# A change to a kernel

A Trainium2 kernel in Tile. Each change is traced through the code before it is run; then its result is given, and at the end why.

## The inputs

From the reference program:

~~~python
D_MODEL = 1024
BATCH = 1
SEQ = 512
DEPTH = 2
CHUNK = 64
Q_BLOCK = 128
CONV_DIM = D_MODEL // 2
CONV_WIDTH = 3
HG_HEADS = 4
HG_DK = 128
HG_DV = (D_MODEL // 2) // HG_HEADS
HG_FDIM = HG_HEADS * HG_DK
HG_WIDTH = HG_HEADS * HG_DV
SB_HEADS = 16
SB_HEAD_DIM = D_MODEL // SB_HEADS
SB_WIDTH = SB_HEADS * SB_HEAD_DIM
D_FF = 4 * D_MODEL
N_EVEN = (DEPTH + 1) // 2
N_ODD = DEPTH // 2
AB_IN = 3 * CONV_DIM + 2 * HG_FDIM + 2 * HG_WIDTH
AB_MIX = CONV_DIM + HG_WIDTH
AB_SPLITS = [CONV_DIM, 2 * CONV_DIM, 3 * CONV_DIM,
             3 * CONV_DIM + HG_FDIM, 3 * CONV_DIM + 2 * HG_FDIM,
             3 * CONV_DIM + 2 * HG_FDIM + HG_WIDTH]
EPS = 1e-6
kernel_name = "hybrid_chunk_causal_conv_hgrn2_stickbreak"
_drawn_inputs = setup_inputs
def setup_inputs(seed: int = 0) -> dict:
    key = jax.random.key(seed)
    ks = jax.random.split(key, 20)
    nrm = lambda k, shape, s: jax.random.normal(k, shape, jnp.float32) * s
    gain = lambda k, shape: 1.0 + 0.02 * jax.random.normal(k, shape, jnp.float32)
    return {
        "x": nrm(ks[0], (BATCH, SEQ, D_MODEL), 1.0),
        "c": nrm(ks[1], (BATCH, D_MODEL), 1.0),
        "ada_w": nrm(ks[2], (DEPTH, D_MODEL, 6 * D_MODEL), 0.5 * D_MODEL ** -0.5),
        "ada_b": nrm(ks[3], (DEPTH, 6 * D_MODEL), 0.02),
        "norm_mix": gain(ks[4], (DEPTH, D_MODEL)),
        "norm_mlp": gain(ks[5], (DEPTH, D_MODEL)),
        "w_in_ab": nrm(ks[6], (N_EVEN, D_MODEL, AB_IN), D_MODEL ** -0.5),
        "conv_w": nrm(ks[7], (N_EVEN, CONV_WIDTH, CONV_DIM), CONV_WIDTH ** -0.5),
        "hg_norm": gain(ks[8], (N_EVEN, HG_WIDTH)),
        "lb_logits": nrm(ks[9], (DEPTH + 1, HG_FDIM), 0.1),
        "w_out_ab": nrm(ks[10], (N_EVEN, AB_MIX, D_MODEL), AB_MIX ** -0.5),
        "w_qkv": nrm(ks[11], (N_ODD, D_MODEL, 3 * SB_WIDTH), D_MODEL ** -0.5),
        "q_norm": gain(ks[12], (N_ODD, SB_HEAD_DIM)),
        "k_norm": gain(ks[13], (N_ODD, SB_HEAD_DIM)),
        "w_out_c": nrm(ks[14], (N_ODD, SB_WIDTH, D_MODEL), SB_WIDTH ** -0.5),
        "mlp_w1": nrm(ks[15], (DEPTH, D_MODEL, D_FF), D_MODEL ** -0.5),
        "mlp_w2": nrm(ks[16], (DEPTH, D_FF, D_MODEL), D_FF ** -0.5),
    }
def setup_inputs(seed=0):
    import zlib
    import numpy as np
    out = dict(_drawn_inputs(seed))
    spreads = {}
    factors = {'norm_mix': 4.766,
     'norm_mlp': 25.162,
     'hg_norm': 178.758,
     'lb_logits': 7.009,
     'q_norm': 200.0,
     'k_norm': 200.0,
     'w_qkv': 8.0,
     'w_out_c': 8.0}
    for name, (base, spread) in spreads.items():
        noise = np.random.default_rng([zlib.crc32(name.encode()), seed]).standard_normal(out[name].shape)
        drawn = base * np.exp(spread * noise) if base else spread * noise
        out[name] = __import__('jax').numpy.asarray(drawn.astype(out[name].dtype))
    for name, factor in factors.items():
        out[name] = (out[name] * factor).astype(out[name].dtype)
    return out
~~~

## The kernel

This version passes the check below. Parts that the changes do not touch are left out, as marked.

~~~python
import heapq
import math
import numpy as np
import concourse.bass as bass
from concourse import mybir
F32 = mybir.dt.float32
F32R = mybir.dt.float32r
PAT = mybir.dt.bfloat16
BF16 = mybir.dt.bfloat16
I32 = mybir.dt.int32
U8 = mybir.dt.uint8
AF = mybir.ActivationFunctionType
ALU = mybir.AluOpType
PSUM = bass.MemoryType.PSUM
P = 128
T = 512
NT = 8
EPS = 1e-6
RK = -1024.0 / 27.0
RN = -2.0
# ... lines 21 to 31 stand in the diff
    c[:, C_ID:C_ID + P] = np.eye(P)
    c[:, C_O32:C_O32 + 32] = 1.0 / 128
    for j in range(2):
        c[64 * j:64 * j + 64, C_HS + 16 * j:C_HS + 16 * j + 16] = 1.0 / 64
        c[j:4:2, C_SEL4 + 64 * j:C_SEL4 + 64 * j + 64] = 1.0
    for g in range(4):
        c[32 * g, C_SEL + g * P:C_SEL + g * P + 64] = 1.0
        c[32 * g + 16, C_SEL + g * P + 64:C_SEL + (g + 1) * P] = 1.0
    s = np.arange(P)[:, None]
    t = np.arange(P)[None, :]
    for i in range(7):
        m = 1 << i
        full = (s // (2 * m) == t // (2 * m)) & (s % (2 * m) < m)
        c[:, C_LVL + 64 * i:C_LVL + 64 * (i + 1)] = full[:, np.arange(P) % (2 * m) >= m]
    return c
class Handle:
    def __init__(self, ring=None, t=None):
        self.ring, self.t, self.root, self.birth = ring, t, self, None
        self.writer, self.readers, self.users, self.end = None, [], 0, 0.0
    def parts(self, n=2):
        return [Part(self) for _ in range(n)]
# ... lines 53 to 58 left out
class Ring:
    def __init__(self, make, n):
        self.make, self.slots, self.at, self.gate = make, [None] * n, 0, None
    def new(self):
        return Handle(self)
# ... lines 64 to 67 left out
class Graph:
# ... lines 69 to 71 left out
    def op(self, eng, dur, fn, r=(), w=(), prio=1, at=-9.0, lat=None, after=()):
        o = Op(eng, dur, fn, prio, at, self.LAT if lat is None else lat)
        deps = list(after)
        for h in r:
            if h.writer is not None:
                deps.append(h.writer)
        for h in w:
            deps += h.readers
            if h.writer is not None:
                deps.append(h.writer)
            elif h.root.birth is not None:
                deps.append(h.root.birth)
            elif h.root.ring is not None:
                o.births.append(h.root)
                h.root.birth = o
        for h in r:
            h.readers.append(o)
# ... lines 89 to 94 left out
        self.ops.append(o)
        return o
    def wait(self, o, deps):
        for d in dict.fromkeys(deps):
            if d is not o:
                d.succ.append(o)
# ... lines 101 to 117 left out
    def run(self):
        free, cands, left = self.free, {}, len(self.ops)
        for i, o in enumerate(self.ops):
            o.seq = i
            if not o.pending:
                cands.setdefault(o.eng, []).append(o)
        while left:
# ... lines 125 to 147 left out
            for d in o.succ:
                d.ready = max(d.ready, end + (o.lat if d.eng != o.eng else self.SELF if o.eng != "PE" else 0.0))
                d.pending -= 1
                if not d.pending:
                    cands.setdefault(d.eng, []).append(d)
# ... lines 153 to 157 left out
def trunk(tc, x_d, c_d, rep_d, small_d, const_d, ada_d, ws_d, win_d, wv_d, woab_d, w1_d, w2_d, wqk_d, wvc_d, woc_d, out_d):
# ... lines 159 to 167 left out
    x = [base.tile([P, T], F32, name=f"x{i}", tag=f"x{i}") for i in range(NT)]
# ... lines 169 to 183 left out
    H = halves()
    TN = 2.0
    FULL = slice(0, 512)
# ... lines 187 to 190 left out
    def split_w(raw, of=None):
        new = lambda n, tag: of[0].tile([P, 1024], F32R, name=n, tag=tag) if of else wp.tile([P, 1024], F32R, name=n, tag=n, bufs=4)
        hi, lo = [new(n, of and of[1 + i]) for i, n in enumerate(("whi", "wlo"))]
# ... lines 194 to 196 left out
    def load_w(src, of=None):
# ... lines 198 to 203 left out
    def ks(k):
        return slice(k * P, (k + 1) * P)
    def split(t_, hi, lo, sl=FULL):
        act.copy(hi[:, sl], t_[:, sl])
        dve.tensor_tensor(lo[:, sl], t_[:, sl], hi[:, sl].bitcast(F32), op=ALU.subtract)
    def rsqrt(ms, m, c, y):
        dve.tensor_scalar(m, ms, EPS, None, op0=ALU.add)
        rsqrt_of(m, c, y)
    def rsqrt_of(m, c, y):
        dve.tensor_scalar(y.bitcast(I32), m.bitcast(I32), -0.5, 1597463007.0, op0=ALU.mult, op1=ALU.add)
        dve.tensor_tensor(c, y, y, op=ALU.mult)
        dve.tensor_tensor(c, c, m, op=ALU.mult)
        dve.scalar_tensor_tensor(c, c, -10.0 / 3, c, op0=ALU.add, op1=ALU.mult)
        dve.scalar_tensor_tensor(y, c, 5.0, y, op0=ALU.add, op1=ALU.mult)
        dve.tensor_tensor(c, y, y, op=ALU.mult)
        dve.tensor_tensor(c, c, m, op=ALU.mult)
        dve.scalar_tensor_tensor(y, c, -64.0 / 3, y, op0=ALU.add, op1=ALU.mult)
# ... lines 221 to 226 left out
        act.activation(y, a, AF.Exp, scale=-0.5, bias=ls_b)
        rsqrt_step(ms, a, y)
    def rsqrt_step(ms, a, y):
        dve.scalar_tensor_tensor(a, ms, EPS, y, op0=ALU.add, op1=ALU.mult)
        dve.tensor_tensor(a, a, y, op=ALU.mult)
        dve.scalar_tensor_tensor(y, a, -3.0, y, op0=ALU.add, op1=ALU.mult)
    def log_exp_tables():
        tc.keep_in_program_order(act.preload_act_table_set("natural_log_exp_and_others"))
    adap_s = ExitStack()
    adap = pool("adap", stack=adap_s)
    mx_s = ExitStack()
    mp = pool("mix", stack=mx_s)
    mps_s = ExitStack()
    mps = pool("mps", PSUM, mps_s)
    def acc():
        return mps.tile([P, T], F32, name="acc", tag="acc", bufs=4)
    def lv():
        return mps.tile([P, T], F32, name="lv", tag="lv", bufs=2)
# ... lines 245 to 251 stand in the diff
    start_s.enter_context(tc.manual_schedule(engines={mybir.EngineType.PE, mybir.EngineType.DVE, mybir.EngineType.Activation,
                                                      mybir.EngineType.SP}))
    dve.memset(eps_b, LS * EPS)
    dve.memset(ls_b, 0.5 * math.log(LS))
    dve.memset(ones, 1.0 / 1024)
    zeros = mp.tile([P, 256], BF16, name="zeros")
    dve.memset(zeros, 0.0)
    log_exp_tables()
    c8 = mp.tile([8, P], F32, name="c8")
    s8 = mp.tile([P, P], F32, name="s8", tag="T256")
    rep8 = mp.tile([P, 1024], F32, name="rep8", tag="Ft")
    dve.memset(s8, 0.0)
    pool_e.memset(rep8, 0.0)
    lg = [small[:, S_LB + 4 * r:S_LB + 4 * r + 4] for r in range(3)]
    mx, ex, rs = lb[:, 8:12], base.tile([P, 12], F32, name="lbe"), lb[:, 4:8]
    gain = adap.tile([P, 32], F32, name="gain")
    adb = adap.tile([P, 96], F32, name="adb")
    def prepare_columns():
        dve.tensor_scalar(gain, small[:, S_NMIX:S_NMIX + 32], 1.0 / RN, None, op0=ALU.mult)
        dve.tensor_copy(adb, small[:, S_ADAB:S_ADAB + 96])
        for l in range(2):
            for v in (SCALE1, SCALE2):
                c = adb[:, l * 48 + v * 8:l * 48 + v * 8 + 8]
                dve.tensor_scalar(c, c, 1.0, None, op0=ALU.add)
# ... lines 276 to 280 left out
    def lower_bound_end():
        dve.tensor_tensor(rs, ex[:, 0:4], ex[:, 4:8], op=ALU.add)
        dve.tensor_tensor(rs, rs, ex[:, 8:12], op=ALU.add)
        dve.reciprocal(rs, rs)
        dve.tensor_tensor(lb[:, 0:4], ex[:, 0:4], rs, op=ALU.mult)
        dve.tensor_scalar(lb[:, 4:8], lb[:, 0:4], -1.0, 1.0, op0=ALU.mult, op1=ALU.add)
# ... lines 287 to 292 left out
    def ada_dot(l, v, f, raw):
        scr = adap.tile([P, 1024], BF16, name="ascr", tag="ascr", bufs=1)
        col = l * 48 + v * 8 + f
        dve.tensor_tensor_reduce(out=scr, in0=raw, in1=cb, scale=1.0, scalar=0.0, op0=ALU.mult, op1=ALU.add,
# ... lines 297 to 299 left out
    def ada_done(l, v, f0, f1):
        c0, c1 = l * 48 + v * 8 + f0, l * 48 + v * 8 + f1
        if v in (SCALE1, SCALE2):
# ... lines 303 to 305 left out
            dve.tensor_tensor(gsc[:, o0:o1], modr[:, c0:c1], adb[:, c0:c1], op=ALU.add)
            dve.tensor_tensor(gsc[:, o0:o1], gsc[:, o0:o1], gain[:, g + f0:g + f1], op=ALU.mult)
        else:
            dve.tensor_tensor(modc[:, c0:c1], modr[:, c0:c1], adb[:, c0:c1], op=ALU.add)
# ... lines 310 to 313 left out
    for l, v in ((0, GATE1), (0, SCALE2), (0, SHIFT2), (0, GATE2), (1, SCALE1), (1, SHIFT1), (1, GATE1), (1, SCALE2),
                 (1, SHIFT2), (1, GATE2)):
        for f in range(8):
            todo.append((l, v, f))
    def background(n):
        for _ in range(min(n, len(todo))):
# ... lines 320 to 323 left out
    hT = [None] * NT
    def new_h():
        for i in range(NT):
            hT[i] = (base.tile([P, T], F32R, name=f"hh{i}", tag=f"hh{i}"), base.tile([P, T], F32R, name=f"hl{i}", tag=f"hl{i}"))
    def h_tile(i, y, sl, l, which, ysl):
# ... lines 329 to 332 left out
        act.activation(hT[i][0][:, sl], t_[:, sl], AF.Identity, bias=sh)
        dve.scalar_tensor_tensor(hT[i][1][:, sl], t_[:, sl], sh, hT[i][0][:, sl].bitcast(F32), op0=ALU.add, op1=ALU.subtract)
    class Norm:
# ... lines 336 to 338 left out
        def add(self, o, sl):
            hs = [h for h in H if sl.start <= h.start < sl.stop]
            if o not in self.direct and not self.begun.intersection(h.start for h in hs):
# ... lines 342 to 344 left out
                act.activation(self.acc[:, sl], x[o][:, sl], AF.Square)
                return
            q = base.tile([P, T], F32, name="nsq", tag="nsq", bufs=2)
            act.activation(q[:, sl], x[o][:, sl], AF.Square)
# ... lines 349 to 351 left out
            else:
                dve.tensor_tensor(self.acc[:, sl], self.acc[:, sl], q[:, sl], op=ALU.add)
        def finish(self, ps, hf):
            sl = H[hf]
            parts = [self.acc] + [self.sq[o, sl.start] for o in self.direct]
            for i, q in enumerate(parts):
                pe.matmul(ps, ones, q[:, sl], start=(i == 0), stop=(i == len(parts) - 1))
            a = base.tile([P, 256], F32, name="na", tag="na")
            y = base.tile([P, 256], F32, name="ny", tag="ny", bufs=2)
            rsqrt_act(ps, a, y)
            for i in range(NT):
                h_tile(i, y, sl, self.l, self.which, slice(0, 256))
    def x_add(o, ps, sl, l, v):
        dve.scalar_tensor_tensor(x[o][:, sl], ps, mcol(l, v, o), x[o][:, sl], op0=ALU.mult, op1=ALU.add)
    new_h()
    def start():
        S = Graph(0.1, SP=1.65, ACT=1.9, DVE=0.95)
        H_ = Handle
        def on(eng, us, fn, r=(), w=(), prio=0, **kw):
            return S.op(eng, us, fn, r, w, prio, **kw)
        def on_dve(n, *a, **kw):
            return on("DVE", dve_us(n), *a, **kw)
        def on_act(n, *a, psum=False, column=False, **kw):
# ... lines 375 to 384 stand in the diff
        nts = Ring(lambda k: base.tile([P, T], F32, name="nt", tag="nt", bufs=2), 2)
        ews, ws = {}, {}
        def load_e(v, f):
            h = ews[v, f] = er[v].new()
            loads.append(load(1.46, lambda: h.t, ada_d[0, v, f], h))
        def load_s(f, src=None):
            h = ws[f] = raws.new()
            loads.append(load(1.46, lambda: h.t, ws_d[f] if src is None else src, h))
        for what in ORDER0.split():
            if what == "c":
                loads.append(load(0.05, c8, c_d, hc))
            elif what == "r":
# ... lines 397 to 404 stand in the diff
                load_e(SCALE1 if what[0] == "a" else SHIFT1, int(what[1]))
        load_s(8, wv_d[0])
        loads.append(load(0.46, cons, const_d[:, :C_KEEP], H_()))
        order = [on("PE", us, lambda: pe.matmul(sacc[5][:, :256], zeros[:, :P], zeros, start=True, stop=True), (), (), 9, at=t0)
                 for t0, us, n in WARM for _ in range(n)]
        on_act(128, lambda: act.activation(s8[0:8], c8, AF.Exp, scale=-1.0), (hc,), (hs8,), -1)
        on("DVE", 1.3, lambda: (dve.tensor_scalar(s8[0:8], s8[0:8], 1.0, None, op0=ALU.add), dve.reciprocal(s8[0:8], s8[0:8]),
                                dve.tensor_tensor(s8[0:8], s8[0:8], c8, op=ALU.mult)), (hc,), (hs8,), -1)
        hcb, hps = H_().parts(), [H_() for _ in range(8)]
        for j in range(2):
            on("PE", 1.3 - 0.45 * j, lambda j=j: [pe.matmul(sacc[j][:, ks(k)], rep8[:, ks(4 * j + k)], s8, start=(k == 0), stop=(k == 3),
                                                  skip_group_check=True) for k in range(4)], (hs8, hrep), (hps[j],))
            if j == 0:
                on_act(T, lambda: act.copy(cb[:, :T], sacc[0]), (hps[0],), (hcb[0],), psum=True, at=CB0)
            else:
                on_dve(T, lambda: dve.tensor_copy(cb[:, T:], sacc[1]), (hps[1],), (hcb[1],))
        hcol = H_()
        on_dve(300, prepare_columns, (hsm,), (hcol,), 3)
        hlb = H_()
        on("DVE", 0.6, lower_bound, (hsm,), (hlb,), 3, at=30.0)
# ... lines 425 to 452 stand in the diff
        for hf, sl in enumerate(H):
            on_act(256, lambda hf=hf, sl=sl: act.activation(a0[:, sl], msp[hf], AF.Ln, scale=LS, bias=eps_b), (hm[hf],), (ha[hf],),
                   psum=True, column=True)
            on_act(256, lambda sl=sl: act.activation(y0[:, sl], a0[:, sl], AF.Exp, scale=-0.5, bias=ls_b), (ha[hf],), (hy[hf],),
                   column=True)
            on_dve(1140, lambda hf=hf, sl=sl: rsqrt_step(msp[hf], a0[:, sl], y0[:, sl]), (hm[hf],), (ha[hf], hy[hf]),
                   hf)
        for k in range(NT):
            hsc, hsh = H_(), H_()
            for v, h in ((SCALE1, hsc), (SHIFT1, hsh)):
                e = ews[v, k]
                on_dve(1024, lambda v=v, e=e, k=k: ada_dot(0, v, k, e.t), (e, *hcb), (h,), 1)
            on_dve(8, lambda k=k: dve.scalar_tensor_tensor(gsc[:, k:k + 1], modr[:, 8 + k:9 + k], adb[:, 8 + k:9 + k], gain[:, k:k + 1],
                                                           op0=ALU.add, op1=ALU.mult), (hcol,), (hsc,), -1)
            on_dve(8, lambda k=k: dve.tensor_tensor(modc[:, k:k + 1], modr[:, k:k + 1], adb[:, k:k + 1], op=ALU.add), (hcol,), (hsh,), -1)
            t_, hh_, hl_ = nts.new(), [H_() for _ in range(2)], [H_() for _ in range(2)]
            tp_ = t_.parts()
            cuts = [(hf, sl, (hf,)) for hf, sl in enumerate(H)] if k < NHALF else [(0, FULL, (0, 1))]
            for hf, sl, fs in cuts:
# ... lines 472 to 478 stand in the diff
                hT[k][1], t_.t, modc[:, k:k + 1], hT[k][0].bitcast(F32), op0=ALU.add, op1=ALU.subtract),
                (hsh, *tp_, *hh_), hl_, 0)
            w = weights_of(S, on_act, on_dve, ws[k], whis.new(), wlos.new())
            for n, (wi, hi_) in enumerate(((0, 0), (1, 0), (0, 1))):
                h = hl_ if hi_ else hh_
# ... lines 484 to 492 stand in the diff
                order.append(on("PE", 0.64, lambda k=k, j=j, w=w: [pe.matmul(
                    sacc[j], w[wi].t[:, ks(j)], hT[k][hi_], start=False, stop=(hi_ == 1), skip_group_check=True)
                    for wi, hi_ in ((0, 0), (1, 0), (0, 1))], (*w, *hh_, *hl_), (hps[j],), 1))
        wv0 = weights_of(S, on_act, on_dve, ws[8], whis.new(), wlos.new())
        S.chain(order)
        S.chain(loads)
        S.run()
        return wv0[0].t, wv0[1].t
    def weights_of(S, on_act, on_dve, raw, hi, lo):
        on_act(1024, lambda: act.copy(hi.t, raw.t), (raw,), (hi,), 1)
        on_dve(1024, lambda: dve.tensor_tensor(lo.t, raw.t, hi.t.bitcast(F32), op=ALU.subtract), (raw, hi), (lo,), 1)
        return hi, lo
    wv0 = start()
    start_s.close()
    late_constants()
    order_s = ExitStack()
    order_s.enter_context(tc.manual_schedule(engines={mybir.EngineType.PE}))
    clk, heap, count = [0.0], [], [0]
    def later(delay, fn):
# ... lines 512 to 533 left out
    def do_hf(ps, F_, j, h):
        act.activation(F_[:, j], ps, AF.Sigmoid)
        dve.tensor_scalar(F_[:, j], F_[:, j], lb[:, 4 + h:5 + h], lb[:, h:h + 1], op0=ALU.mult, op1=ALU.add)
# ... lines 537 to 540 left out
    act.copy(Qt[:, 0], sacc[0])
    dve.tensor_copy(Qt[:, 1], sacc[1])
    for j in range(2):
        do_hf(sacc[2 + j], Ft, j, j)
    F2 = mp.tile([P, 2, T], F32, name="F2", tag="F2")
    Q2 = mp.tile([P, 2, T], F32, name="Q2", tag="Q2")
    for j in range(2):
        do_hf(sacc[4 + j], F2, j, 2 + j)
    for j in range(2):
        act.copy(Q2[:, j], sacc[6 + j])
    vt = [mp.tile([P, T], F32, name=f"vt{t}", tag=f"vt{t}") for t in range(4)]
    def v_g():
        vps = [acc() for _ in range(4)]
        w = wv0
        for c in range(4):
            for kk in range(2):
                k = 2 * c + kk
                for t in range(4):
                    wc = slice(kk * T, (kk + 1) * T)
                    hh, hl = hT[k][0][:, ks(t)], hT[k][1][:, ks(t)]
                    pe.matmul(vps[t], hh, w[0][:, wc], start=(k == 0), stop=False)
                    pe.matmul(vps[t], hh, w[1][:, wc], start=False, stop=False)
                    pe.matmul(vps[t], hl, w[0][:, wc], start=False, stop=(k == NT - 1))
# ... lines 564 to 569 left out
    def lin(i, use, *args):
        ps = acc()
        w = load_w(win_d[i])
        for k in range(NT):
            mm3(ps, w, ks(k), hT[k], FULL, k == 0, k == NT - 1)
# ... lines 575 to 577 left out
    def hgrn_pair(hp, F_, Q_):
# ... lines 579 to 582 left out
        dve.tensor_scalar(k1, f1, -1.0, 1.0, op0=ALU.mult, op1=ALU.add)
# ... lines 584 to 591 left out
        yield STEPS[hp][0]
        for j in range(2):
            ps = lv()
            for c in range(4):
                pe.matmul(ps[:, ks(c)], K_[:, j, ks(c)], Q_[:, j, ks(c)], start=True, stop=True)
# ... lines 597 to 599 left out
        def level(i, m):
# ... lines 601 to 611 left out
            for j in range(2):
                for c in range(4):
                    qs = Q_[:, j, ks(c)].rearrange("p (n two m) -> p n two m", two=2, m=m)[:, :, 1, :]
                    o_ = ps[:, (4 * j + c) * 64:(4 * j + c + 1) * 64].rearrange("p (n m) -> p n m", m=m)
                    pe.matmul(o_, K_[:, j, ks(c)], qs, start=True, stop=True)
# ... lines 617 to 621 left out
        def levels01():
            for j in range(2):
                ps = lv()
                for c in range(4):
                    pe.matmul(ps[:, ks(c)], K_[:, j, ks(c)], q01[j][:, c].rearrange("p a b -> p (a b)"), start=True, stop=True)
# ... lines 627 to 634 left out
        for i in range(1, 9):
# ... lines 636 to 649 left out
            yield STEPS[hp][i]
            if i == 1:
                levels01()
                continue
            if i == 7:
                A2 = [mp.tile([P, 768], F32, name=f"A2{j}", tag=f"A2{j}") for j in range(2)]
            if i < 7:
                level(i, m)
                continue
            for j in range(2):
                ps = lv()
                if i == 7:
                    for c in range(2):
                        pe.matmul(ps[:, ks(c)], K_[:, j, ks(2 * c)], Q_[:, j, ks(2 * c + 1)], start=True, stop=True)
                    act.copy(A2[j][:, 0:256], ps[:, 0:256])
                else:
                    for c in range(2):
                        pe.matmul(ps[:, c * 256:(c + 1) * 256], K_[:, j, ks(c)], Q_[:, j, 256:512], start=True, stop=True)
                    act.copy(A2[j][:, 256:768], ps)
                clk[0] += 0.43 if i == 7 else 0.86
        yield STEPS[hp][9]
        for j in range(2):
            h = 2 * hp + j
            po = misc()
            vh = [vt[c][:, ks(h)] for c in range(4)]
            seq = []
            for c in range(4):
                seq.append((po[:, ks(c)], vh[c], A[:, j, ks(c)]))
            for c in range(2):
                seq.append((po[:, ks(2 * c + 1)], vh[2 * c], A2[j][:, ks(c)]))
            for c in range(2):
                seq.append((po[:, 256:512], vh[c], A2[j][:, 256 + c * 256:512 + c * 256]))
            for n_, (o_, l_, r_) in enumerate(seq):
                pe.matmul(o_, l_, r_, start=(n_ == 0), stop=(n_ == len(seq) - 1), skip_group_check=True)
# ... lines 684 to 687 left out
    y = [None] * NT
    def o_norm():
        yield 2.0
        rows = misc()
        for h in range(4):
            q = base.tile([P, T], F32, name="nsq", tag="nsq", bufs=2)
            act.activation(q, osb[h], AF.Square)
# ... lines 695 to 703 left out
        for h in range(4):
            bc = misc()
            pe.matmul(bc, sel[:, ks(h)], ehl[:, 0], start=True, stop=False)
            pe.matmul(bc, sel[:, ks(h)], ehl[:, 1], start=False, stop=True)
# ... lines 708 to 725 left out
    def conv(i):
        p3 = []
        for r in range(3):
            yield from lin(4 + 3 * i + r, p3.append)
# ... lines 730 to 733 left out
            elif r == 1:
# ... lines 735 to 739 left out
                dve.scalar_tensor_tensor(cv, u[:, 1:T + 1], cw[1], cv, op0=ALU.mult, op1=ALU.add)
                dve.scalar_tensor_tensor(cv, u[:, 0:T], cw[0], cv, op0=ALU.mult, op1=ALU.add)
# ... lines 742 to 752 left out
    order = (4, 5, 6, 7, 0, 1, 2, 3)
    def proj(os, w, sl):
        ps = [acc()[:, :sl.stop - sl.start] for _ in os]
        for part in (order[:4], order[4:]):
            for i, o in enumerate(os):
                for k in part:
                    mm3(ps[i], w[i], ks(k), y[k], sl, k == order[0], k == order[-1])
                    yield 0.00125 * (sl.stop - sl.start)
        for i, o in enumerate(os):
            x_add(o, ps[i], sl, 0, GATE1)
            nrm.add(o, sl)
    HALVED = (4, 5, 6, 7)
    PLACES = {5: (mp, "F2", "Q2"), 6: (mp, "Ft", "Kt")}
    run(proj((0, 1, 2), [load_w(woab_d[o]) for o in (0, 1, 2)], FULL))
    for o in range(3, HALVED[0]):
        run(proj((o,), [load_w(woab_d[o])], FULL))
    ws = {o: load_w(woab_d[o], PLACES.get(o)) for o in HALVED}
    for hf in range(2):
        for o in HALVED:
            run(proj((o,), [ws[o]], H[hf]))
        if hf == 0:
            new_h()
            later(TN, lambda: nrm.finish(misc()[:, :256], 0))
# ... lines 776 to 784 left out
    def mlp(l, last, hp, head):
        hid = [None] * 16
        def relu2(j, ps):
# ... lines 788 to 791 left out
            act.activation(s_, r, AF.Square)
            split(s_, *hid[j])
        nrm = Norm(1, 0, (5, 6, 7)) if not last else None
        for hb in range(2):
# ... lines 796 to 798 left out
            for j in range(j0, 16):
                w = load_w(w1_d[l, hb * 16 + j])
                ps = acc()
                for k in range(NT):
                    mm3(ps, w, ks(k), hT[k], FULL, k == 0, k == NT - 1)
# ... lines 804 to 807 left out
            for o in range(8 if hb == 0 else 5):
                ps = acc()
                for c in range(2):
                    w = load_w(w2_d[l, hb, o, c])
                    for k in range(8):
                        mm3(ps, w, ks(k), hk[c * 8 + k], FULL, c == 0 and k == 0, c == 1 and k == 7)
                x_add(o, ps, FULL, l, GATE2)
                if hb == 1:
                    if last:
                        sync.dma_start(out_d[o], x[o])
                    else:
                        nrm.add(o, FULL)
# ... lines 820 to 824 left out
        for o in range(5, 8):
            w = load_w(w2_d[l, 1, o, 0])
            for hf in range(2):
                banks[bank[0] % 8] = o, hf
                ps[o, hf] = acc(256)
                for k in range(8):
                    mm3(ps[o, hf], w, ks(k), hk[k], H[hf], k == 0, False)
        return nrm, ps, banks, hk[8:], [load_w(w2_d[l, 1, o, 1]) for o in range(5, 8)]
    def mlp_head(l, nin, hp):
# ... lines 834 to 837 left out
        def head(hf):
            ps = [acc(256) for _ in range(3)]
            for k in range(NT):
                for j in range(3):
                    mm3(ps[j], w[j], ks(k), hT[k], H[hf], k == 0, k == NT - 1)
                yield 0.96
            for j in range(3):
# ... lines 845 to 847 left out
                act.activation(s_[:, H[hf]], r[:, :256], AF.Square)
                split(s_, *hid[j], H[hf])
# ... lines 850 to 859 left out
    order_s.enter_context(tc.manual_schedule(engines={mybir.EngineType.PE, mybir.EngineType.DVE, mybir.EngineType.Activation,
# ... lines 861 to 865 left out
    def bank_ring(bs):
        r = Ring(lambda k: pp.tile([P, T], F32, name=f"b{bs[k]}", tag=f"b{bs[k]}"), len(bs))
        for k, b in enumerate(bs):
# ... lines 869 to 871 left out
    tail = {k: Handle(t=t_) for k, t_ in ps_t.items()}
# ... lines 873 to 875 left out
    w_tail = [(Handle(t=hi), Handle(t=lo)) for hi, lo in w_t]
# ... lines 877 to 879 left out
    def in_ap(shape, dt, name, n=1):
        r = ring(lambda: ap, shape, dt, name, n)
        ap_rings.append(r)
# ... lines 883 to 885 left out
    def one_tile(ts, i):
        r = Ring(lambda k: ts[i], 1)
        ap_rings.append(r)
# ... lines 889 to 893 left out
    rrs = [in_ap([P, 16], F32, f"r{i}", n) for i, n in enumerate((2, 1, 3, 3))]
    yts = in_ap([P, 16], F32R, "yt", 2)
    xh = {(o, hf): Handle() for o in range(NT) for hf in range(2)}
    new_h()
    def h_parts(tiles):
        ps = [(hi.parts(), lo.parts()) for hi, lo in tiles]
        return [[(hi[hf], lo[hf]) for hi, lo in ps] for hf in range(2)]
    hh = h_parts([[Handle(t=t_) for t_ in hl] for hl in hT])
    def on_act(n, fn, r, w, prio=1, psum=False, column=False, **kw):
        return G.op("ACT", act_us(n, psum, column), fn, r, w, prio, **kw)
    def on_dve(n, fn, r, w, prio=1, **kw):
        return G.op("DVE", dve_us(n), fn, r, w, prio, **kw)
    def on_pe(dur, fn, r, w, prio=0, **kw):
        return G.op("PE", dur, fn, r, w, prio, **kw)
    kg, hkg = base.tile([P, 1], F32, name="kg"), Handle()
# ... lines 909 to 911 left out
    on_dve(100, k_gain, (), (hkg,), 1)
    UNITS = ((1, 0), (2,), (3,))
    def spans_of(i):
        spans, off = [], 0
        for i, b in enumerate(UNITS[i]):
            spans.append((b, off, off + i, P * (b + 1)))
# ... lines 918 to 920 left out
    def open_attention():
# ... lines 922 to 925 left out
        pat, at = ap.tile([P, 2568], PAT, name="pat"), 0
        pool_e.memset(pat, 0.0)
        for i in range(3):
            spans, nn, nw = spans_of(i)
            pats.append(pat[:, at:at + 2 * nw])
# ... lines 931 to 937 left out
    loads = []
    def weights(src, of=None):
        raw, hi, lo = raws.new(), (of or whis).new(), (of or wlos).new()
        loads.append(G.op("SP", 1.5, lambda: sync.dma_start(raw.t, src), (), (raw,), 1, lat=2.1))
        after = () if of is None else [q.writer for q in QQ[7]]
        on_act(1024, lambda: act.copy(hi.t, raw.t), (raw,), (hi,), 1, after=after)
        on_dve(1024, lambda: dve.tensor_tensor(lo.t, raw.t, hi.t.bitcast(F32), op=ALU.subtract), (raw, hi), (lo,), 1)
# ... lines 945 to 950 left out
    class NormTasks:
        def __init__(self, direct, acc=None, begun=()):
            self.direct, self.acc, self.sq, self.begun = direct, (acc or ring(base, [P, T], F32, "nss").new()).parts(), {}, set(begun)
        def add(self, o, hf):
            sl, acc = H[hf], self.acc[hf]
            if o in self.direct or hf in self.begun:
                q = nsqs.new()
                on_act(256, lambda: act.activation(q.t[:, sl], x[o][:, sl], AF.Square), (xh[o, hf],), (q,), 0)
                if o in self.direct:
                    self.sq[o, hf] = q
                else:
                    on_dve(256, lambda: dve.tensor_tensor(acc.t[:, sl], acc.t[:, sl], q.t[:, sl], op=ALU.add), (q, acc), (acc,), 0)
                return
            self.begun.add(hf)
            on_act(256, lambda: act.activation(acc.t[:, sl], x[o][:, sl], AF.Square), (xh[o, hf],), (acc,), 0)
    def finish(parts, hf, l, which, table, at=-9.0):
        sl, ps, a, y = H[hf], miscs.new(), nass.new(), nys.new()
        for i, q in enumerate(parts):
            on_pe(0.44, lambda i=i, q=q: pe.matmul(ps.t[:, :256], ones, q.t[:, sl], start=(i == 0), stop=(i == len(parts) - 1)),
                  (q,), (ps,), 0, at=at)
        m = lambda: ps.t[:, :256]
        on_act(256, lambda: act.activation(a.t, m(), AF.Ln, scale=LS, bias=eps_b), (ps,), (a,), 0, psum=True, column=True, after=table)
        on_act(256, lambda: act.activation(y.t, a.t, AF.Exp, scale=-0.5, bias=ls_b), (a,), (y,), 0, column=True)
        on_dve(256, lambda: dve.scalar_tensor_tensor(a.t, m(), EPS, y.t, op0=ALU.add, op1=ALU.mult), (ps, y), (a,), 0)
        on_dve(256, lambda: dve.tensor_tensor(a.t, a.t, y.t, op=ALU.mult), (y, a), (a,), 0)
        on_dve(256, lambda: dve.scalar_tensor_tensor(y.t, a.t, -3.0, y.t, op0=ALU.add, op1=ALU.mult), (a, y), (y,), 0)
        for i in range(NT):
            t_, g, sh = nts.new(), l * 16 + which * 8 + i, mcol(l, SHIFT1 if which == 0 else SHIFT2, i)
            hi, lo = hh[hf][i]
            on_dve(310, lambda i=i, t_=t_, g=g: dve.scalar_tensor_tensor(t_.t[:, sl], x[i][:, sl], gsc[:, g:g + 1], y.t,
                   op0=ALU.mult, op1=ALU.mult), (xh[i, hf], y), (t_,), 0)
            on_act(256, lambda t_=t_, sh=sh, hi=hi: act.activation(hi.t[:, sl], t_.t[:, sl], AF.Identity, bias=sh), (t_,), (hi,), 0,
                   column=True)
            on_dve(310, lambda t_=t_, sh=sh, hi=hi, lo=lo: dve.scalar_tensor_tensor(lo.t[:, sl], t_.t[:, sl], sh,
                   hi.t[:, sl].bitcast(F32), op0=ALU.add, op1=ALU.subtract), (t_, hi), (lo,), 0)
    QQ, KK, kraw, sqs, rq, oT, vs = {}, {}, {}, {}, {}, {}, {}
    def q_evict(p, ps, cut, sl):
        n, low = sl.stop - sl.start, slice(T + sl.start, T + sl.stop)
        if sl.start == 0:
            QQ[p] = [stqs.new() for _ in range(2)]
        sq = sqs[p, 0, sl.start] = nsqs.new()
        on_act(n, lambda: act.activation(sq.t[:, sl], cut(ps.t), AF.Square), (ps,), (sq,), 0, psum=True)
        for j in range(2):
            me, other = slice(64 * j, 64 * j + 64), slice(64 - 64 * j, 128 - 64 * j)
            t_ = QQ[p][j]
            on_act(n, lambda me=me, t_=t_: act.copy(t_.t[me, sl], cut(ps.t)[me]), (ps,), (t_,), 0, psum=True)
            on_dve(n, lambda me=me, t_=t_: dve.tensor_tensor(t_.t[me, low], cut(ps.t)[me], t_.t[me, sl].bitcast(F32),
# ... lines 998 to 1001 left out
    def k_evict(p, ps, cut, sl):
        n = sl.stop - sl.start
        if sl.start == 0:
            kraw[p] = kraws.new()
        sq = sqs[p, 1, sl.start] = nsqs.new()
        on_act(n, lambda: act.copy(kraw[p].t[:, sl], cut(ps.t)), (ps,), (kraw[p],), 0, psum=True)
        on_act(n, lambda: act.activation(sq.t[:, sl], cut(ps.t), AF.Square), (ps,), (sq,), 0, psum=True)
    def mean_squares(p, bs, s0):
        if bs[0] == 0:
            rq[p] = [rrs[i].new() for i in range(4)]
        ms, row, col, m = miscs.new(), rows_.new(), miscs.new(), rq[p][0]
        sl, n = slice(P * bs[0], P * bs[-1] + P), P * len(bs)
        for s in range(2):
            on_pe(0.13, lambda s=s, sq=sqs[p, s, s0]: pe.matmul(ms.t[64 + 32 * s:96 + 32 * s, sl], hs, sq.t[:, sl], start=True, stop=True),
                  (sqs[p, s, s0],), (ms,), 0)
        on_act(n, lambda: act.copy(row.t[64:, sl], ms.t[64:, sl]), (ms,), (row,), 0, psum=True)
        def flip():
            for b in bs:
                pe.transpose(col.t[:, 64 * b:64 * b + 64], row.t[64:, ks(b)], ident[64:, 64:])
        on_pe(0.08 * len(bs), flip, (row,), (col,), 0)
        bb = slice(bs[0], bs[-1] + 1)
        on_dve(16, lambda: dve.tensor_scalar(
            m.t.rearrange("p (s b h) -> p s b h", s=2, b=4)[:, :, bb],
            col.t[:, 0:256].rearrange("p (b s h r) -> p s b h r", b=4, s=2, h=2)[:, :, bb, :, 0], EPS, None, op0=ALU.add), (col,), (m,), 1)
    def qk_norm(p):
        m, c, y, ny = rq[p]
        on_dve(1430, lambda: rsqrt_of(m.t, c.t, y.t), (m,), (c, y), 1)
        on_dve(16, lambda: dve.tensor_scalar(ny.t, y.t, -1.0, None, op0=ALU.mult), (y,), (ny,), 1)
        tr, row, bc, r, yt = miscs.new(), krows.new(), miscs.new(), kraw[p], yts.new()
        yb = lambda: y.t[:, 8:16].rearrange("p (b h) -> p b h", h=2)
        yv = lambda: yt.t.rearrange("p (b q h) -> p b q h", q=2, h=2)
        on_dve(16, lambda: dve.tensor_copy(yv()[:, :, 0], yb()), (y,), (yt,), 1)
        on_dve(16, lambda: dve.tensor_tensor(yv()[:, :, 1], yb(), yv()[:, :, 0].bitcast(F32), op=ALU.subtract), (y, yt), (yt,), 1)
        def flip():
            for b in range(4):
                pe.transpose(tr.t[0:4, ks(b)], yt.t[:, 4 * b:4 * b + 4].bitcast(F32), ident)
        on_pe(0.49, flip, (yt,), (tr,), 0)
        on_act(512, lambda: act.copy(row.t, tr.t[0:4]), (tr,), (row,), 1, psum=True)
        on_pe(0.22, lambda: pe.matmul(bc.t, sel4, row.t, start=True, stop=True), (row,), (bc,), 0)
        on_dve(570, lambda: dve.scalar_tensor_tensor(r.t, r.t, kg, bc.t, op0=ALU.mult, op1=ALU.mult), (r, bc, hkg), (r,), 1)
        KK[p] = []
        for j in range(2):
            me, other = slice(64 * j, 64 * j + 64), slice(64 - 64 * j, 128 - 64 * j)
            K_ = stks.new()
            on_act(512, lambda me=me, K_=K_: act.copy(K_.t[me], r.t[me]), (r,), (K_,), 1)
            on_dve(512, lambda me=me, other=other, K_=K_: dve.tensor_tensor(K_.t[other], r.t[me], K_.t[me].bitcast(F32),
                   op=ALU.subtract), (r, K_), (K_,), 1)
            KK[p].append(K_)
    sig = []
    def unit_z(p, i):
        spans, nn, nw = spans_of(i)
        z, om, be = [zts.new() for _ in range(2)], oms[i].new(), bes[i].new()
        K_, Q_, y, ny = KK[p], QQ[p], rq[p][2], rq[p][3]
        def logits(j):
            for b, off, _, n in spans:
                zz, kk = z[j].t[:, off:off + max(256, n)], K_[j].t[:, :max(256, n)]
                pe.matmul(zz, Q_[j].t[:, ks(b)], kk, start=(off == 0), stop=False, skip_group_check=True)
                pe.matmul(zz, Q_[j].t[:, ks(4 + b)], kk, start=False, stop=True, skip_group_check=True)
        for j in range(2):
            on_pe(sum(2 * max(256, n) * 0.00042 for _, _, _, n in spans), lambda j=j: logits(j), (K_[j], Q_[j]), (z[j], om, be), 0)
        for out, sc in ((om, ny), (be, y)):
            for j in range(2):
                for b, off, to, n in spans:
                    c, o0 = 2 * b + j, j * nw + to
                    sig.append(on_act(n, lambda out=out, sc=sc, j=j, off=off, n=n, c=c, o0=o0: act.activation(
                        out.t[:, o0:o0 + n], z[j].t[:, off:off + n], AF.Sigmoid, scale=sc.t[:, c:c + 1]), (z[j], sc), (out,), 2, psum=True, column=True))
        s_ = lambda: om.t[:, ::-1]
        on_dve(2 * nw, lambda: dve.tensor_tensor_scan(s_(), s_(), pats[i][:, ::-1], 0.0, op0=ALU.mult, op1=ALU.max), (om,), (om,), 2)
        w_ = lambda: be.t[:, :2 * nw - 1]
        on_dve(2 * nw, lambda: dve.tensor_tensor(w_(), w_(), om.t[:, 1:2 * nw], op=ALU.mult), (om, be), (be,), 2)
        return om, be
    def unit_t(be, i):
        spans, nn, nw = spans_of(i)
        for j in range(2):
            tp = zts.new()
            def flip(j=j, tp=tp):
                for b, off, to, n in spans:
                    for c in range(b + 1):
                        o_ = off + P * c
                        w0 = j * nw + to + P * c
                        pe.transpose(tp.t[:, o_:o_ + P], be.t[:, w0:w0 + P], ident)
            on_pe(nn * 0.0009, flip, (be,), (tp,), 0)
            on_act(nn, lambda j=j, tp=tp: act.copy(be.t[:, j * nn:(j + 1) * nn], tp.t[:, :nn]), (tp,), (be,), 2, psum=True)
    def unit_a(be, p, i):
        spans, nn, _ = spans_of(i)
        t0, nt = P * min(UNITS[i]), P * len(UNITS[i])
        po, v, vh = miscs.new(), vs[p // 2], 2 * (p % 2)
        if i == 0:
            oT[p] = list(zip(*[oTs.new().parts() for _ in range(2)]))
        oh, ol = oT[p][0 if t0 < 256 else 1]
        def products():
            first = [True, True]
            for b, off, _, n in spans:
                for c in range(b + 1):
                    for j in range(2):
                        orow = slice(64 * j, 64 * j + 64)
                        hcol = slice((vh + j) * 64, (vh + j + 1) * 64)
                        w0 = j * nn + off + P * c
                        pe.matmul(po.t[orow, P * b - t0:P * (b + 1) - t0], v.t[:, c, hcol], be.t[:, w0:w0 + P],
                                  start=first[j], stop=(c == b), skip_group_check=True)
# ... lines 1102 to 1104 left out
        on_act(nt, lambda: act.copy(oh.t[:, ts], po.t[:, :nt]), (po,), (oh,), 2, psum=True)
        on_dve(nt, lambda: dve.tensor_tensor(ol.t[:, ts], po.t[:, :nt], oh.t[:, ts].bitcast(F32), op=ALU.subtract), (po, oh), (ol,), 2)
    whole, half = lambda t_: t_, lambda t_: t_[:, :256]
    def qk_stream(p):
        ops = []
        for s in range(2):
            w, ps = weights(wqk_d[p, s]), accs.new()
            ops += [mm3h(ps, whole, w, ks(k), (hh[0][k], hh[1][k]), FULL, k == 0, k == NT - 1, T) for k in range(NT)]
            (k_evict if s else q_evict)(p, ps, whole, FULL)
# ... lines 1114 to 1116 left out
    def v_stream(g):
        vs[g] = v = vrs.new()
        w, ops, h = [weights(wvc_d[g, c]) for c in range(2)], [], hh
        for t2 in range(2):
            ps = accs.new()
            for tt in range(2):
                t = 2 * t2 + tt
                for k in range(NT):
                    def fn(t=t, t2=t2, tt=tt, k=k, ps=ps):
                        o_ = ps.t[:, tt * 256:(tt + 1) * 256]
                        wc = slice((k % 4) * 256, (k % 4 + 1) * 256)
                        h_, l_ = [a.t[:, ks(t)] for a in h[t2][k]]
                        wh, wl = w[k // 4][0].t[:, wc], w[k // 4][1].t[:, wc]
                        pe.matmul(o_, h_, wh, start=(k == 0 and tt == 0), stop=False, skip_group_check=True)
                        pe.matmul(o_, h_, wl, start=False, stop=False, skip_group_check=True)
                        pe.matmul(o_, l_, wh, start=False, stop=(k == NT - 1), skip_group_check=True)
                    ops.append(on_pe(0.34, fn, w[k // 4] + h[t2][k], (ps,), 1))
            on_act(T, lambda t2=t2, ps=ps: act.copy(v.t[:, 2 * t2:2 * t2 + 2], ps.t.rearrange("p (a b) -> p a b", a=2)),
# ... lines 1135 to 1137 left out
    def wout(part, hf, w, norm=None):
        pairs, sl, ops = PARTS[part], FULL if hf is None else H[hf], []
        n = sl.stop - sl.start
        for o in range(8):
            ps = (zts if hf else accs).new()
            for i, p in enumerate(pairs):
# ... lines 1144 to 1146 left out
                ops.append(mm3h(ps, lambda t_: t_[:, :n], w[c], ks(r), oT[p] if hf is None else oT[p][hf:hf + 1], sl, i == 0, i == len(pairs) - 1, n))
            xs = tuple(xh[o, f] for f in ((0, 1) if hf is None else (hf,)))
            on_dve(n + 60, lambda o=o, ps=ps: x_add(o, ps.t[:, :n], sl, 1, GATE1), (ps,) + xs, xs, 0)
            if norm is not None:
                norm.add(o, hf)
        return ops
    def by_half(hf, n):
        return [(k, s) for k in range(NT) for s in range(n)] if hf == 0 else [(k, s) for s in range(n) for k in range(NT)]
    nt_ = NormTasks(nin.direct, Handle(t=nin.acc), range(2))
    hid = [tuple(Handle(t=t_) for t_ in hl) for hl in hk_t]
    order = []
    for hf in range(2):
        for o in range(5, 8):
            order += [mm3h(tail[o, hf], whole, w_tail[o - 5], ks(k), (hid[k],), H[hf], False, k == 7, 256) for k in range(8)]
# ... lines 1161 to 1168 left out
    for hf in range(2):
# ... lines 1170 to 1192 left out
    for hf in range(2):
# ... lines 1194 to 1212 left out
    for hf, sl in enumerate(H):
# ... lines 1214 to 1229 left out
    _, ps, _, hk, ws = mlp(1, True, h1, [(a.t, b.t) for a, b in hid])
    for hf in range(2):
# ... lines 1232 to 1242 left out
def layout(i):
# ... lines 1244 to 1266 left out
    order = [24, 25, 26, 27]
# ... lines 1268 to 1272 left out
    A["w1"] = np.stack([_tiles(f["mlp_w1"][l]) for l in range(2)])
    w2 = f["mlp_w2"].reshape(2, 2, 2, 8, P, 8, P)
# ... lines 1275 to 1284 left out
def kernel(**inputs):
# ... lines 1286 to 1291 left out
    for name, a in A.items():
        arrays[f"in_{name}"] = a
        args.append(nc.dram_tensor(f"in_{name}", a.shape, F32, kind="ExternalInput").ap())
# ... lines 1295 to 1300 left out
~~~

## The check

Each version is built for the chip and then run in the instruction-level simulator with its race detector on. The run must end, and the outputs must be finite and agree with the reference within bounds. A version can fail by a data race, a semaphore race, a deadlock, NaN or inf, wrong values, a read of memory that it has not written, or a refusal by the build. The simulator fills memory that was never written with NaN and refuses most reads of bytes that still belong to an earlier tile. Tile gives a tile its slot at its first write; tiles of one tag take their slots in the order in which the code first writes them, while other ready work may be reordered; a deadlock over slots is found when the kernel is built.

## Change 1, to the kernel above

~~~diff
--- before.py
+++ after.py
@@ -21,11 +21,11 @@
 S_NMIX, S_NMLP, S_ADAB, S_CONV, S_HGN, S_LB, S_QN, S_KN, S_END = 0, 16, 32, 128, 140, 144, 156, 157, 158
 C_ID, C_O32, C_HS, C_SEL4, C_KEEP = 0, 128, 160, 192, 320
 C_SEL, C_LVL, C_END = 320, 832, 1280
-ORDER0 = "x0 c x1 x2 r x3 s x4 x5 x6 x7 a0 b0 w0 a1 b1 w1 a2 b2 w2 a3 b3 w3 a4 b4 w4 a5 b5 w5 a6 b6 w6 a7 b7 w7"
-CB0 = 8.8
+ORDER0 = "c x0 x1 r x2 x3 x4 x5 x6 x7 s a0 b0 w0 X0 X1 X2 X3 X4 X5 X6 X7 a1 b1 w1 a2 b2 w2 a3 b3 w3 a4 b4 w4 a5 b5 w5 a6 b6 w6 a7 b7 w7"
+CB0 = 0.0
 NSQ, NHALF, WARM = 7, 1, ((1.0, 0.213, 19), (8.0, 0.107, 6), (11.0, 0.107, 12))
 PARTS = ((0, 1), (2, 3, 4), (5, 6, 7))
-STEPS = ((5.5, 7.0, 3.4, 2.5, 2.5, 2.5, 2.5, 2.5, 2.5, 2.5), (3.4, 7.0, 3.4, 2.5, 2.5, 2.5, 2.5, 2.5, 2.5, 2.5))
+STEPS = ((4.5, 7.0, 3.4, 2.5, 2.2, 2.5, 3.5, 2.5, 2.2, 2.5), (3.4, 8.5, 2.8, 2.5, 2.5, 2.8, 2.5, 2.5, 2.5, 2.5))
 SHIFT1, SCALE1, GATE1, SHIFT2, SCALE2, GATE2 = range(6)
 def constants():
     c = np.zeros((P, C_END), np.float32)
@@ -245,7 +245,8 @@
     def misc():
         return mps.tile([P, T], F32, name="misc", tag="misc", bufs=2)
     sacc = [acc() for _ in range(4)] + [lv() for _ in range(2)]
-    msp = [misc()[:, :256] for _ in range(2)]
+    msp = misc()
+    msp = [msp[:, :256], msp[:, 256:]]
     sacc += [misc() for _ in range(2)]
     cb = adap.tile([P, 1024], F32, name="cb")
     start_s = ExitStack()
@@ -375,10 +376,10 @@
             return on("ACT", act_us(n, psum, column), *a, **kw)
         def load(us, tile_, src, h, eng=sync, **kw):
             return on("SP", us, lambda: eng.dma_start(tile_() if callable(tile_) else tile_, src), (), (h,), lat=0.95, **kw)
-        hx, hc, hs8, hrep, hsm = [H_() for _ in range(NT)], H_(), H_(), H_(), H_()
+        hx, hc, hs8, hrep, hsm = [H_().parts() for _ in range(NT)], H_(), H_(), H_(), H_()
         loads = []
-        def load_x(i):
-            loads.append(load(0.73, x[i], x_d[i], hx[i]))
+        def load_x(i, hf):
+            loads.append(load(0.46, x[i][:, H[hf]], x_d[i][:, H[hf]], hx[i][hf]))
         raws, whis, wlos = [Ring(lambda k, n=n, dt=dt, b=b: wp.tile([P, 1024], dt, name=n, tag=n, bufs=b), b)
                             for n, dt, b in (("raw", F32, 3), ("whi", F32R, 4), ("wlo", F32R, 4))]
         er = {v: Ring(lambda k, v=v: mp.tile([P, 1024], F32, name="eraw", tag=f"y{2 * k + (v == SHIFT1)}"), 2) for v in (SCALE1, SHIFT1)}
@@ -397,8 +398,8 @@
                 loads.append(load(0.3, rep8[0:8], rep_d, hrep))
             elif what == "s":
                 loads.append(load(0.25, small, small_d, hsm))
-            elif what[0] == "x":
-                load_x(int(what[1]))
+            elif what[0] in "xX":
+                load_x(int(what[1]), int(what[0] == "X"))
             elif what[0] == "w":
                 load_s(int(what[1]))
             else:
@@ -425,28 +426,30 @@
         on("ACT", 0.2, lambda: act.activation(ex, ex, AF.Exp), (), (hlb,), 3)
         on("DVE", 0.8, lower_bound_end, (), (hlb,), 3)
         sqa = base.tile([P, T], F32, name="nss", tag="nss")
-        hsq = H_(t=sqa)
+        hsq = H_(t=sqa).parts()
         sqs = Ring(lambda k: base.tile([P, T], F32, name="nsq", tag="nsq", bufs=2), 2)
         sq_tags = Ring(lambda k: mp.tile([P, T], F32, name="sqt", tag=f"vt{k}") if k < 4 else
                        mp.tile([P, 2, T], F32, name="sqt", tag=("F2", "Q2", "A", "Kt")[k - 4])[:, 0], 8)
-        parts = []
-        for i in range(NT):
-            if i == 0:
-                on_act(T, lambda: act.activation(sqa, x[0], AF.Square), (hx[0],), (hsq,))
-            elif i < NSQ:
-                q = sq_tags.new()
-                on_act(T, lambda i=i, q=q: act.activation(q.t, x[i], AF.Square), (hx[i],), (q,), -1)
-                on_dve(T, lambda q=q: dve.tensor_tensor(sqa, sqa, q.t, op=ALU.add), (q, hsq), (hsq,), -1)
-            else:
-                q = sqs.new()
-                on_act(T, lambda i=i, q=q: act.activation(q.t, x[i], AF.Square), (hx[i],), (q,), -1)
-                parts.append(q)
-        parts.append(hsq)
+        qs = [None] + [sq_tags.new() if i < NSQ else sqs.new() for i in range(1, NT)]
         hm = [H_() for _ in range(2)]
-        for n, q in enumerate(parts):
-            for hf, sl in enumerate(H):
+        for hf, sl in enumerate(H):
+            parts = []
+            for i in range(NT):
+                if i == 0:
+                    on_act(256, lambda sl=sl: act.activation(sqa[:, sl], x[0][:, sl], AF.Square), (hx[0][hf],), (hsq[hf],), hf)
+                    continue
+                if hf == 0:
+                    qs[i] = (qs[i], qs[i].parts())
+                q, qp = qs[i]
+                on_act(256, lambda i=i, q=q, sl=sl: act.activation(q.t[:, sl], x[i][:, sl], AF.Square), (hx[i][hf],), (qp[hf],), -1 + hf)
+                if i < NSQ:
+                    on_dve(256, lambda q=q, sl=sl: dve.tensor_tensor(sqa[:, sl], sqa[:, sl], q.t[:, sl], op=ALU.add), (qp[hf], hsq[hf]), (hsq[hf],), -1 + hf)
+                else:
+                    parts.append((q, qp[hf]))
+            parts.append((Handle(t=sqa), hsq[hf]))
+            for n, (q, h) in enumerate(parts):
                 on("PE", 0.43, lambda n=n, q=q, hf=hf, sl=sl: pe.matmul(msp[hf], ones, q.t[:, sl], start=(n == 0),
-                                                                          stop=(n == len(parts) - 1)), (q,), (hm[hf],))
+                                                                      stop=(n == len(parts) - 1)), (h,), (hm[hf],))
         a0 = mp.tile([P, T], F32, name="a0", tag="u0")
         y0 = mp.tile([P, 2, T], F32, name="y0", tag="Qt")[:, 0]
         ha, hy = [H_() for _ in range(2)], [H_() for _ in range(2)]
@@ -472,7 +475,7 @@
                 n = sl.stop - sl.start
                 on_dve(n + 54, lambda k=k, t_=t_, sl=sl: dve.scalar_tensor_tensor(
                     t_.t[:, sl], x[k][:, sl], gsc[:, k:k + 1], y0[:, sl], op0=ALU.mult, op1=ALU.mult),
-                    (hx[k], hsc, *[hy[f] for f in fs]), [tp_[f] for f in fs], -1 if k == 0 and hf == 0 else 0)
+                    (*[hx[k][f] for f in fs], hsc, *[hy[f] for f in fs]), [tp_[f] for f in fs], -1 if k == 0 and hf == 0 else 0)
                 on_act(n, lambda k=k, t_=t_, sl=sl: act.activation(hT[k][0][:, sl], t_.t[:, sl], AF.Identity, bias=modc[:, k:k + 1]),
                        (hsh, *[tp_[f] for f in fs]), [hh_[f] for f in fs], 0, column=True)
             on_dve(T + 54, lambda k=k, t_=t_: dve.scalar_tensor_tensor(
@@ -484,9 +487,13 @@
                 if k == NT - 1:
                     break
                 for hf, sl, fs in cuts if not hi_ else [(0, FULL, (0, 1))]:
-                    order.append(on("PE", 8 * 0.000417 * (sl.stop - sl.start), lambda k=k, wi=wi, hi_=hi_, sl=sl, w=w: [pe.matmul(
-                        sacc[j][:, sl], w[wi].t[:, ks(j)], hT[k][hi_][:, sl], start=(k == 0 and wi == 0 and hi_ == 0 and sl.start == 0),
-                        stop=False, skip_group_check=True) for j in range(8)], (w[wi], *[h[f] for f in fs]), hps, 1))
+                    js = [(j, sl) for j in range(8)]
+                    if sl != FULL:
+                        js[7:] = [(7, FULL)] if hf else []
+                    order.append(on("PE", 8 * 0.000417 * (sl.stop - sl.start), lambda k=k, wi=wi, hi_=hi_, js=js, w=w: [pe.matmul(
+                        sacc[j][:, sl], w[wi].t[:, ks(j)], hT[k][hi_][:, sl],
+                        start=(k == 0 and wi == 0 and hi_ == 0 and sl.start == 0), stop=False, skip_group_check=True)
+                        for j, sl in js], (w[wi], *[h[f] for f in (range(hf + 1) if k < NHALF and not hi_ else fs)]), [hps[j] for j, _ in js], 1))
             else:
                 continue
             for j in range(8):
~~~

### Trace

1. Hunks in diff order.
 - `ORDER0`, `CB0`, `STEPS`: load order (`c` first, x halves `x0..x7`, then `s a0 b0 w0`, then halves `X0..X7`), the earliest time of the `cb` copy, and step delays of `hgrn_pair`.
 - `msp`: two `misc` tiles become one, cut into columns 0:256 and 256:512 of one bank. `sacc[6]` and `sacc[7]` become the second and third tiles of tag `misc` (bufs=2).
 - `hx`, `load_x`: parts per half; each DMA moves `[128, 256]`.
 - Token parsing: `"xX"`.
 - Square sums: done per half on `sqa`, `qs`, `hsq`, then PE into `msp[hf]`.
 - `t_` reads `hx[k][f]`.
 - k=0 matmuls: list `js`, where `sacc[7]` is left out of the first half and written `FULL` in the second.

2. Tokens. `c`, `r`, `s` match by equality; `x3` and `X3` give halves 0 and 1. All eight x, X, a, b and w tokens occur, so `ws[0..7]` and `ews` are complete, and `load_s(8)` follows. `S.chain(loads)` fixes SP order. Could a chained load wait on a ring slot whose release needs a later load? Before `X7` only a0, b0 and w0 are requested, with 2, 2 and 3 slots free. Later, a2 needs `ada_dot` of a0, which needs `hcb` from c and r, already loaded. w3 needs only the split of w0. `whis` reuse needs the k=0 matmuls, which need x and X halves, all of them earlier in the chain. No cycle appears.

3. Does each x reader have its bytes? `x[i][:, H[hf]]` is written under `hx[i][hf]`. The Square of half hf reads `hx[i][hf]`; the `t_` op reads `hx[k][f] for f in fs`, with fs=(0,) then (1,) for k=0 and (0,1) for k≥1. Every half read has its writer listed, and the slices match.

4. Handles. `qs[1..6]` come from `sq_tags` (8 slots), `qs[7]` from `sqs`. On hf=0 each entry becomes `(root, parts)`; on hf=1 it is unpacked. The first write of part 0 has no writer and no birth, so `h.root.birth = o`; part 1 then takes `deps.append(h.root.birth)`, so `q.t` exists when the second Square runs. The `Part` class is left out; the printed `oTs.new().parts()` and `nss` ring use show parts of ring handles with `.t`. Six handles in eight slots never reuse one. `hsq` has no ring, and `Handle(t=sqa)` only carries `.t`.

5. Late binding: the PE lambda uses `len(parts)` when run, after `parts` was rebound to the hf=1 list. NSQ=7 makes both lists [q7, sqa], length 2, so `stop` lands on n=1 both times. The additions keep the order 0..6 per column, so the values match the former sum.

6. One bank, two groups. Could `start` of hf=1 clear written bits between hf=0's two matmuls? The Trainium skill's PSUM page says the first flagged matmul clears bits over the whole 2 KiB bank, not data. Then hf=0's second matmul would overwrite. hf=0's n=1 needs the six half adds after `x7`. hf=1's n=0 needs the Square of `X7`, and between `x7` and `X7` the chain carries 0.25 + 3×1.46 + 8×0.46, about 8.3 µs. Six 256-column adds at priority -1 take far less. PE is under `manual_schedule`, so the order chosen by this model is the issued order, and matmuls complete in program order. The hf=0 sum therefore ends first; clearing its bits afterwards leaves its data. The printed chooser loop is partly missing, but the margin is several times the work.

7. Bank collisions in `msp`: ACT `Ln` and DVE `rsqrt_step` read columns 0:256 while PE writes 256:512, and ACT and DVE may read different halves. These are accesses to one tile, and Tile serializes same-bank pairs of two engines within a tensor, following emission order. Engine orders come from that same emission order, so the added waits cannot form a cycle.

8. Slots of `misc`: `msp` takes one, `sacc[6]` the other on its first write in k=0 hf=0. `sacc[7]` must wait for all readers of `msp`. With PE's order fixed, if its first write were emitted before the half 1 matmuls into `msp`, the build would find a deadlock. For k=0, hf=0, `js[7:] = []` gives j=0..6 only. For hf=1, `js[7:] = [(7, FULL)]`, with reads of `h[f] for f in range(2)`. `hh_[f]` needs `tp_[f]`, which needs `hy[f]`; the last writer of `hy[f]` is the `rsqrt_step` op, the final reader of `msp[f]`. Both halves' reads therefore precede `sacc[7]`'s first write. Closed by the `range(hf + 1)` dependency.

9. Start flags, where `sl` inside the comprehension is the one from `js`. wi=0, hf=0: j=0..6 start True on 0:256. hf=1: j=0..6 have `sl.start` 256, so False, and the bits there were cleared, so they overwrite. j=7 FULL has start 0, so True, over 512 columns. wi=1: hf=0 updates 0..6, hf=1 updates 0..6 plus 7 FULL, all accumulating. The hi_=1 pass has `sl == FULL`, so all eight. Each column of `sacc[7]` gets each product exactly once. For k=3, `cuts` is FULL and `js` is unmodified; k=7 takes the `break` and then the `for j in range(8)` loop, all j. The write list `[hps[j] for j, _ in js]` matches.

10. Other PSUM users: `sacc[5][:, :256]` warm-up and `sacc[0]`, `sacc[1]` for `cb` precede by `order` or `hps`. `CB0=0.0` only relaxes a time; the copy still needs `hps[0]`.

11. `STEPS`: the values are yielded delays; both rows keep ten entries, so index 9 exists. Printed steps allocate `lv()` and evict it within the step. The heap code and some tag users are left out, so a changed interleaving of PE work cannot be followed fully; the sums move 33.4 to 32.8 and 31.3 to 32.5.

12. Weighing. The riskiest access is the first write of `sacc[7]` into the former `msp` bank, closed by `js[7:] = [(7, FULL)] if hf else []` with the `range(hf + 1)` reads. Second is the bank-wide clear between the two sums, closed by the load chain and PE order. What remains is the unseen effect of `STEPS`. The forecast is a pass.

Verdict before the run: it passes the check (chance of passing: 86 in 100).

### Result

The version passed the check.

## Why change 1 passed

A near version deadlocked:

~~~text
DeadlockException: Deadlock detected!
Tile u_1461 (needed by I-1462, InstMemset from kernel.py::738) is waiting for a slot of tag 'u' (without tag= or offset=, a tile's tag is its name) of pool 'mix' (bufs=1); all of that tag's slots are held by u_1263.
Tile misc_97 (needed by I-283, InstMatmult from kernel.py::450) is waiting for a slot of tag 'misc' (without tag= or offset=, a tile's tag is its name) of pool 'mps' (bufs=2); all of that tag's slots are held by misc_98, misc_99.
Tile eraw_355 (needed by I-356, InstDMACopy from kernel.py::377) is waiting for a slot of tag 'y3' of pool 'mix' (bufs=1); all of that tag's slots are held by eraw_284.
[cut]
~~~

From that version to this one:

~~~diff
--- before.py
+++ after.py
@@ -246,5 +246,6 @@
         return mps.tile([P, T], F32, name="misc", tag="misc", bufs=2)
     sacc = [acc() for _ in range(4)] + [lv() for _ in range(2)]
-    msp = [misc()[:, :256] for _ in range(2)]
+    msp = misc()
+    msp = [msp[:, :256], msp[:, 256:]]
     sacc += [misc() for _ in range(2)]
     cb = adap.tile([P, 1024], F32, name="cb")
@@ -487,7 +488,11 @@
                     break
                 for hf, sl, fs in cuts if not hi_ else [(0, FULL, (0, 1))]:
-                    order.append(on("PE", 8 * 0.000417 * (sl.stop - sl.start), lambda k=k, wi=wi, hi_=hi_, sl=sl, w=w: [pe.matmul(
-                        sacc[j][:, sl], w[wi].t[:, ks(j)], hT[k][hi_][:, sl], start=(k == 0 and wi == 0 and hi_ == 0 and sl.start == 0),
-                        stop=False, skip_group_check=True) for j in range(8)], (w[wi], *[h[f] for f in fs]), hps, 1))
+                    js = [(j, sl) for j in range(8)]
+                    if sl != FULL:
+                        js[7:] = [(7, FULL)] if hf else []
+                    order.append(on("PE", 8 * 0.000417 * (sl.stop - sl.start), lambda k=k, wi=wi, hi_=hi_, js=js, w=w: [pe.matmul(
+                        sacc[j][:, sl], w[wi].t[:, ks(j)], hT[k][hi_][:, sl],
+                        start=(k == 0 and wi == 0 and hi_ == 0 and sl.start == 0), stop=False, skip_group_check=True)
+                        for j, sl in js], (w[wi], *[h[f] for f in (range(hf + 1) if k < NHALF and not hi_ else fs)]), [hps[j] for j, _ in js], 1))
             else:
                 continue
~~~

The risk is the two slots of tag `misc`. Three tiles want them before the start phase ends: the mean-square tile, `sacc[6]` and `sacc[7]`. The code makes `msp` one tile (`msp[:, :256]`, `msp[:, 256:]`), so it and `sacc[6]` fill both slots. `sacc[7]` is kept out of the first half by `js[7:] = [(7, FULL)] if hf else []`, and its first write needs `h[f]` for both halves through `range(hf + 1)`. `hh_[f]` needs `hy[f]`, last written by `rsqrt_step`, the last reader of `msp[f]`, so the slot is free by then.

The near version kept two `msp` tiles and wrote all eight `sacc` in the first half. By the order of the `misc()` calls, `misc_97` is likely `msp[1]`, and `misc_98`, `misc_99` likely `sacc[6]`, `sacc[7]`. Half 0 finished early and the two `sacc` tiles took both slots. They are released only after products that need half 1, and half 1 needs `misc_97`. The waits on tags `u` and `y3` are likely downstream.

The rule, slot at first write with `bufs=2`, comes from the statement of Tile under the check, the code and the message. The earlier kernel also had two `msp` tiles, but there each square covered whole `x[i]`, so both halves' sums became ready together rather than several loads apart.

The trace in hindsight. Step 8 decided it: it found the slot conflict, the held-back `sacc[7]` and the `range(hf + 1)` dependency, and the near run shows a deadlock over the same tag, though in another form: there the tile left waiting is a separate `msp` tile, where step 8 described `sacc[7]` waiting for the slot of `msp`. Step 9's start flags recount correctly, as do step 6's 8.31 µs and step 11's sums.

Step 6 is loose in "the six half adds after `x7`": the adds read the squares of `x1` to `x6`, and only the matmul of `q7` waits for `x7`, so the margin is no smaller than stated.

Step 11 goes beyond the printed lines in "Printed steps allocate `lv()` and evict it within the step": evictions are printed only for the two `A2[j]` copies; those of the first scores, `level` and `levels01` stand in left-out lines, and the last step uses `misc()`.

Step 6 rests on modelled times and a partly unseen chooser, step 4 on the left-out `Part` class, step 11 on the left-out heap code. The pass settles these doubts for the simulator's check; a chip run is not run.

To carry over. When a start phase is split into halves that become ready at different times, list the first writes of every tile of a small PSUM tag, and check that each tile taking a reused slot depends on the last reader of both halves.
